# A change to a kernel

A Trainium2 kernel in raw Bass. Each change is traced through the code before it is run; then its result is given, and at the end why.

## The inputs

From the reference program:

~~~python
D_MODEL = 1024
BATCH = 1
SEQ = 512
DEPTH = 1
DA_HEADS = 8
DA_HEAD_DIM = 64
DA_V_DIM = 2 * DA_HEAD_DIM
DA_QK_W = DA_HEADS * 2 * DA_HEAD_DIM
DA_V_W = DA_HEADS * DA_V_DIM
Q_BLOCK = 128
DIL_PAIRS = ((128, 1), (512, 4), (2048, 16))
DIL_HEADS_PER_GROUP = 4
DIL_HEADS = DIL_HEADS_PER_GROUP * len(DIL_PAIRS)
DIL_HEAD_DIM = 64
DIL_W = DIL_HEADS * DIL_HEAD_DIM
DIL_OUT_W = DIL_HEADS_PER_GROUP * DIL_HEAD_DIM
N_BRANCH = 2
IN_COLS = 2 * DA_QK_W + DA_V_W + 3 * DIL_W + N_BRANCH * D_MODEL
ROPE_THETA = 500000.0
ROT_DIM = 16
D_FF = 2816
EPS = 1e-6
NEG = -1e30
DEPTH_2 = 2
N_EVEN = (DEPTH_2 + 1) // 2
N_ODD = DEPTH_2 // 2
ROPE_THETA_2 = 10000.0
BLOCK = 128
A_HEADS = 8
A_KV_HEADS = 2
A_GROUP = A_HEADS // A_KV_HEADS
A_HEAD_DIM = D_MODEL // 16
A_WINDOW = 128
A_WIDTH = A_HEADS * A_HEAD_DIM
A_KV_WIDTH = A_KV_HEADS * A_HEAD_DIM
B_WIDTH = D_MODEL // 2
POOL_WINDOWS = (2, 4, 8, 16)
B_GROUPS = len(POOL_WINDOWS)
B_GROUP_DIM = B_WIDTH // B_GROUPS
C_HEADS = 8
def setup_inputs(seed=0):
    out = dict(first_inputs(seed))
    for name, value in second_inputs(seed + 1).items():
        if name != "x":
            out[name + "_2"] = value
    return out
def setup_inputs(seed=0):
    import zlib
    import numpy as np
    out = dict(_drawn_inputs(seed))
    spreads = {}
    factors = {'g_post_ffn2': 3.168,
     'e_norm_mix_2': 6.667,
     'e_sink_2': 8.0,
     'e_pool_scale_2': 7.427,
     'o_norm_mix_2': 3.296,
     'o_g_cq_2': 21.602,
     'o_g_ckv_2': 59.238,
     'o_conv_b_2': 51.587,
     'o_lru_ba_2': 200.0,
     'o_lru_bx_2': 200.0,
     'norm_mlp_2': 9.907,
     'final_norm_2': 23.114}
    for name, (base, spread) in spreads.items():
        noise = np.random.default_rng([zlib.crc32(name.encode()), seed]).standard_normal(out[name].shape)
        drawn = base * np.exp(spread * noise) if base else spread * noise
        out[name] = __import__('jax').numpy.asarray(drawn.astype(out[name].dtype))
    for name, factor in factors.items():
        out[name] = (out[name] * factor).astype(out[name].dtype)
    return out
~~~

## The kernel

This version passes the check below. Parts that the changes do not touch are left out, as marked.

~~~python
import concourse.bass as bass
from concourse import mybir
from contextlib import ExitStack
import numpy as np
S = 512
D = 1024
KD = 8
FF1 = 2816
FF2 = 4096
EPS = 1e-6
NEG = -1e30
COLS = ["g_pre_ffn1:8", "g_post_ffn1:8", "g_pre_mix:8", "g_post_mix:8", "g_pre_ffn2:8", "g_post_ffn2:8",
# ... lines 13 to 28 left out
def stream_plan():
    plan = []
    def add(key, mat, k0, kts, c0, w):
        plan.append((key, mat, k0, kts, c0, w))
    def col(tag, mat, n, kt=8, k_from=0):
        for k0, m in groups(kt):
            add((tag, n, k0), mat, k_from + k0, m, n * 128, 128)
    def ffn(tag, gu, down):
        for half in range(2):
            for f in range(11):
                col(tag + "g" + str(half), gu + "g", half * 11 + f)
                col(tag + "u" + str(half), gu + "u", half * 11 + f)
            for n in range(8):
                col(tag + "d" + str(half), down, n, 11, half * 11)
# ... lines 43 to 81 left out
    mlp(0)
    col("ocq", "o_in_cq", 0)
# ... lines 84 to 89 stand in the diff
        col("oo", "o_out", n)
    mlp(1)
    return plan
def odd_order():
    def head(h):
        if h < 8:
            out.extend([(("uq", h, 0), "uq", 0, 2, h * 96, 96), (("ukn", h, 0), "ukn", 0, 1, h * 64, 128)])
    out = []
    head(0)
# ... lines 99 to 105 stand in the diff
class Said:
    def __init__(self, name, args, named):
        self.name, self.args, self.named, self.incs = name, args, named, []
    def then_inc(self, sem, n):
        self.incs.append((sem, n))
        return self
class Say:
    def matmul(self, *a, **k):
        return Said("matmul", a, k)
    def transpose(self, *a, **k):
        return Said("transpose", a, k)
    def activation(self, *a, **k):
        return Said("activation", a, k)
    def tensor_tensor(self, *a, **k):
        return Said("tensor_tensor", a, k)
    def tensor_scalar(self, *a, **k):
        return Said("tensor_scalar", a, k)
    def scalar_tensor_tensor(self, *a, **k):
        return Said("scalar_tensor_tensor", a, k)
# ... lines 125 to 128 left out
    def tensor_copy(self, *a, **k):
        return Said("tensor_copy", a, k)
    def stream_shuffle(self, *a, **k):
        return Said("stream_shuffle", a, k)
# ... lines 133 to 138 left out
class Queue:
    def __init__(self, sem, quiet=False):
        self.sem, self.n, self.items, self.seen, self.quiet = sem, 0, [], {}, quiet
    def __call__(self, fn, *waits, sig=None):
        ws = []
        for t in waits:
# ... lines 145 to 147 left out
            if self.seen.get(id(sem), 0) < val:
                self.seen[id(sem)] = val
                ws.append((sem, val))
# ... lines 151 to 165 left out
    def __init__(self, ap, free=()):
        self.ap, self.free = ap, tuple(free)
class Ring:
    def __init__(self, aps, free=()):
        self.slots = [a if isinstance(a, Slot) else Slot(a, free) for a in aps]
        self.i = 0
    def full(self):
        return all(s.free is None for s in self.slots)
    def take(self):
        n = len(self.slots)
        for _ in range(n):
            s = self.slots[self.i % n]
            self.i += 1
            if s.free is not None:
                s.was, s.free = s.free, None
                return s
        raise AssertionError("every buffer is in use")
class HL:
    def __init__(self, hi, lo, n):
        self.his, self.los, self.tok = [hi(k) for k in range(n)], [lo(k) for k in range(n)], [()] * n
    def hi(self, k):
        return self.his[k]
    def lo(self, k):
        return self.los[k]
def program(nc, t):
    f32, f32r, i32 = mybir.dt.float32, mybir.dt.float32r, mybir.dt.int32
    A = mybir.AluOpType
    F = mybir.ActivationFunctionType
    AX = mybir.AxisListType
    MUL, ADD, SUB, MAX, MIN = A.mult, A.add, A.subtract, A.max, A.min
# ... lines 196 to 198 left out
    with ctx:
        def sb(name, shape, dt=f32, where=ctx):
            return where.enter_context(nc.sbuf_tensor(name, shape, dt))
        def sem(name):
            return ctx.enter_context(nc.semaphore(name))
        pe = Queue(sem("s_pe"), quiet=True)
        act = Queue(sem("s_act"))
        dve = Queue(sem("s_dve"))
        pool_q = Queue(sem("s_pool"))
        def pool(fn, *waits):
            return pool_q(fn, (pool_q.sem, pool_q.n), *waits)
# ... lines 210 to 218 left out
        tmps = sb("tmps", [128, 4, S])
# ... lines 220 to 225 stand in the diff
        ident = sb("ident", [128, 128])
        ones = sb("ones", [128, 128])
        sm = sb("sm", [128, 64])
        banks = [ctx.enter_context(nc.psum_tensor(f"bank{i}", [128, 512], f32)) for i in range(8)]
        bank = [Slot(b[:, :]) for b in banks]
        G = Ring(bank[0:4])
        SB = Ring(bank[2:6])
        TB = Ring(bank[6:7])
        MB = Ring(bank[7:8])
        def share_banks(n):
            G.slots = bank[0:n]
        T = Ring([tmps[:, i, :] for i in range(4)])
        FT = Ring([ftmps[:, i, :] for i in range(2)])
        SSR = Ring([ssb[:, 0, :]])
        SMR = Ring([sm[:, 8 * i:8 * i + 8] for i in range(8)])
        def load(dst, src, *waits):
            s = sem(f"s_ld{load.n}")
            load.n += 1
            sp(lambda e: e.dma_start(dst, src).then_inc(s, 16), *waits)
            return (s, 16)
        load.n = 0
        offs, at = [], 0
        for _, _, _, kts, _, w in plan:
# ... lines 249 to 255 left out
        def fetch():
            c = state["raw"]
            state["raw"] += 1
            L = plan[c][3] * plan[c][5]
            i = c % NR
            src = t["stream"][offs[c]:offs[c] + 128 * L].rearrange("(p l) -> p l", p=128)
            sp(lambda e: e.dma_start(wraw[i][:, 0:L], src).then_inc(wsem[i], 16), *raw_free[i])
        def split():
            c = state["split"]
            state["split"] += 1
            L = plan[c][3] * plan[c][5]
# ... lines 267 to 285 left out
            def part(k, a=0, b=w):
                return (whi[j][:, k * w + a:k * w + b], wlo[j][:, k * w + a:k * w + b])
            def release(tok):
                w_free[j] = (tok,)
            return part, ready[c], release, plan[c][3]
        for _ in range(NR):
            fetch()
        def mm3(out, st, mv, waits, first, last, sig):
            (sh, sl), (mh, ml) = st, mv
            pe(lambda e: e.matmul(out, sh, mh, start=first, stop=False), *waits)
            pe(lambda e: e.matmul(out, sh, ml, start=False, stop=False))
            return pe(lambda e: e.matmul(out, sl, mh, start=False, stop=last), sig=sig)
        def feat(keys, X, ring=None, m=128, k_from=0):
# ... lines 299 to 313 left out
        def run(gen):
            while True:
                try:
                    next(gen)
                except StopIteration as s:
                    return s.value
# ... lines 320 to 345 left out
        token_major.guard = ()
        t_cols = load(cols[:, :], t["cols"])
# ... lines 348 to 350 left out
        def C(name, j=0, n=1):
            a = places[name][0] + j
            return cols[:, a:a + n]
        def DC(j, n=1):
            return dcols[:, j:j + n]
# ... lines 356 to 372 left out
        def column_sums(ss, tok, ring):
            b = ring.take()
            for i in range(4):
                p = pe(lambda e, i=i: e.matmul(b.ap[:, i:i + 1], ss.ap[:, i * 128:i * 128 + 128], ones[:, 0:1],
                                               start=True, stop=True), *b.was, *tok, sig=i == 3)
            ss.free = (p,)
            return b, p
        def spread(r, d, ring):
            b = ring.take()
            for i in range(4):
                p = pe(lambda e, i=i: e.matmul(b.ap[:, i * 128:i * 128 + 128], r[:, i:i + 1].to_broadcast([128, 128]),
                                               ident[:, :], start=True, stop=True), d, *b.was, sig=i == 3)
            return b, p
        def rstd(ss, tok, inv_n, ring=None):
            ring = ring or MB
            b, p = column_sums(ss, tok, ring)
            q = SMR.take()
            v = dve(lambda e: e.tensor_scalar(q.ap[:, 0:4], b.ap[:, 0:4], inv_n, EPS, MUL, ADD), p, *q.was)
            b.free = (v,)
            d = rsqrt(q.ap[:, 4:8], q.ap[:, 0:4], v)
            b, p = spread(q.ap[:, 4:8], d, ring)
# ... lines 394 to 401 stand in the diff
                if self.first:
                    self.tok = (act(lambda e: e.activation(self.ss.ap, src, F.Square), *waits, *self.ss.was),)
                    self.first = False
                    return self.tok[0]
                q = (ring or T).take()
                a = act(lambda e: e.activation(q.ap, src, F.Square), *waits, *q.was)
                d = dve(lambda e: e.tensor_tensor(self.ss.ap, self.ss.ap, q.ap, ADD), a, *self.tok)
                q.free = (d,)
                self.tok = (d,)
                return a
        class Scale:
            def __init__(self):
                self.stage, self.half = 2, 0
# ... lines 415 to 417 left out
            def step(self):
# ... lines 419 to 428 left out
                elif self.stage == 1:
                    b, p = spread(self.col, self.tcol, MB)
                    self.tok = act(lambda e: e.activation(rb[:, :], b.ap, F.Copy), p, (dve.sem, dve.n))
                    b.free = (self.tok,)
                self.stage = min(self.stage + 1, 2)
            def scaled(self, dst, b, *waits):
                assert self.stage == 2
                return dve(lambda e: e.tensor_tensor(dst, b, rb[:, :], MUL), self.tok, *waits)
        R = Scale()
        def to_parts(src, X, k, waits, free):
            a = act(lambda e: e.activation(X.hi(k), src, F.Copy), *waits, *free)
            d = dve(lambda e: e.tensor_tensor(X.lo(k), src, X.hi(k).bitcast(f32), SUB), a, *waits, *free)
            X.tok[k] = (a, d)
            return a, d
        H = HL(lambda k: hhi[:, k, :], lambda k: hlo[:, k, :], 8)
# ... lines 444 to 451 left out
        def post_norm(sy, gain, ytok, nxt, hfree, natural=False):
# ... lines 453 to 467 left out
                        g = pool(lambda e: e.tensor_tensor(xb[:, j, :], xb[:, j, :], q.ap, ADD), d, *x["tok"][j])
# ... lines 469 to 487 left out
        def residual(X, keys, nxt, hfree):
            sx = Sum()
            for n in range(8):
# ... lines 491 to 497 left out
                sx.add(x["buf"][:, n, :], d)
            if nxt:
# ... lines 500 to 506 stand in the diff
                alo = sb(tag + "alo", [128, 11, S], f32r, ph)
# ... lines 508 to 512 left out
                for half in range(2):
                    f = 0
                    if half == 0:
                        bg, bu = feat2((tag + "g0", 0, 0), (tag + "u0", 0, 0))
                        R.step()
                        b1, t1 = run(feat([(tag + "g0", 1, 0)], H))
                        R.step()
                        gate(ACTV, afree, bg, bu, bg.tok, bu.tok, 0)
# ... lines 521 to 526 stand in the diff
                        gate(ACTV, afree, bg, bu, tg, tu, f)
# ... lines 528 to 546 left out
        def gate(ACTV, afree, bg, bu, tg, tu, f):
# ... lines 548 to 551 left out
            d = R.scaled(u.ap, bu.ap, tu, *u.was)
            bu.free = (d,)
# ... lines 554 to 559 stand in the diff
            operand(j, lambda j: C("g_pre_ffn1", j), ())
        sx = Sum()
# ... lines 562 to 568 stand in the diff
        odhi = sb("odhi", [128, 2, S], f32r, mix)
        odlo = sb("odlo", [128, 2, S], f32r, mix)
        OA = HL(lambda k: oahi[:, k, :], lambda k: oalo[:, k, :], 8)
# ... lines 572 to 579 stand in the diff
        guard = (end, x["tok"][7][0])
        QK = Ring([qk[:, i, :] for i in range(8)], guard)
# ... lines 582 to 636 stand in the diff
                yield
# ... lines 638 to 645 left out
        def fill(n):
            for _ in range(n):
                if filler["gen"] is None:
                    return
                try:
                    next(filler["gen"])
                except StopIteration:
                    filler["gen"] = None
# ... lines 654 to 659 left out
        token_major.guard = (*x["tok"][7],)
# ... lines 661 to 666 stand in the diff
                yield from qk_tile(("ka", h, 0), H)
            for g in range(3):
                yield from qk_tile(("qd", 2 * g, 0), H)
                yield from qk_tile(("kd", 2 * g, 0), H)
        share_banks(2)
# ... lines 672 to 678 stand in the diff
                tb = T_ring.take()
                for i in range(m):
                    p = pe(lambda e, i=i, c=c, tb=tb: e.transpose(
                        tb.ap[:, i * 128:i * 128 + 128], src[:, (c + i) * 128:(c + i) * 128 + 128], ident[:, :]),
                        tok, *tb.was, sig=i == m - 1)
                a = act(lambda e, c=c, m=m, tb=tb: e.activation(
# ... lines 685 to 690 stand in the diff
            sl = slice(i * 128, i * 128 + 128)
            es, r = [EB.take(), EB.take()], SMR.take()
            bs = []
# ... lines 694 to 710 left out
            e0, e1 = es
            d = dve(lambda e: e.tensor_scalar(e0.ap, e0.ap, r.ap[:, 6:7], None, MUL), d)
# ... lines 713 to 764 stand in the diff
        vd_v = ya[:, 0:6, :].rearrange("p a b -> p (a b)").rearrange("p (t n) -> p t n", t=4)
        token_major.guard = (t_vafree,)
        share_banks(4)
        EB = Ring([eb[:, 768 * i:768 * i + 768] for i in range(4)], (t_vafree,))
# ... lines 769 to 776 left out
        def dil_unit(j, i):
# ... lines 778 to 802 left out
            d = dve(lambda e: e.reciprocal(r.ap[:, 3:4], r.ap[:, 2:3]), a)
# ... lines 804 to 816 stand in the diff
                p = pe(lambda e, kb=kb, vt=vt, c0=c0: e.matmul(
                    out.ap[rows, sl], vd_v[:, vt, c0:c0 + 64], et.ap[:, kb * 128:kb * 128 + 128],
                    start=kb == 0, stop=kb == 5), *toks, t_vd, *out.was, sig=kb == 5)
            et.free = (p,)
            if i == 3:
                hi, lo = odhi[rows, j // 2, :], odlo[rows, j // 2, :]
# ... lines 823 to 832 left out
        with ExitStack() as ph:
# ... lines 834 to 859 left out
            for n in range(8):
                b, tok = run(feat([("wo", n, 0)], MG))
                a = act(lambda e, n=n, b=b: e.activation(ya[:, n, :], b.ap, F.Copy), tok, *a_end)
                a2 = sy.add(ya[:, n, :], a)
# ... lines 864 to 869 left out
        end = ffn("f2", lambda j: DC(8 + j), lambda j: C("e_norm", j), natural=True)
        guard = (end, *x["tok"][7])
        with ExitStack() as ph:
            chi = sb("chi", [128, 8, S], f32r, ph)
            clo = sb("clo", [128, 8, S], f32r, ph)
# ... lines 875 to 887 stand in the diff
            up = [sb(f"up{i}", [128, PW], where=ph) for i in range(3)]
            t_ic = load(icnt[:, :, :], t["icnt"].partition_broadcast(128), *guard)
# ... lines 890 to 893 left out
            def window_means(z):
# ... lines 895 to 912 left out
                part, toks, release, _ = weights(("pool", 0, 0))
                for g in range(4):
# ... lines 915 to 919 left out
                    q.free = to_parts(q.ap, CAT, 4 + g, (d,), guard)
# ... lines 921 to 927 stand in the diff
            R.step()
            bs = [G.take() for _ in range(3)]
            part, toks, release, _ = weights(("ev", 0, 0))
            for tt in range(4):
# ... lines 932 to 937 stand in the diff
                    tok = mm3(bs[tt].ap[:, 0:128], (H.hi(k)[:, sl], H.lo(k)[:, sl]), part(k),
                              (*toks, *H.tok[k], *bs[tt].was), k == 0, k == 7, True)
                bs[tt].tok = tok
            release(tok)
            for tt in range(4):
                t_ve = act(lambda e: e.activation(ve[:, tt, :], bs[tt].ap[:, 0:128], F.Copy,
                                                  scale=R.col[:, tt:tt + 1]), bs[tt].tok, R.tcol, *guard)
# ... lines 945 to 954 left out
            def even_unit(n, c, i):
# ... lines 956 to 974 left out
                d = dve(lambda e: e.reciprocal(r.ap[:, 5:6], r.ap[:, 4:5]), d)
# ... lines 976 to 988 stand in the diff
                                                     start=kt == k0, stop=kt == k1 - 1),
                           *toks, t_ve, *out.was, sig=kt == k1 - 1)
                et.free = (p,)
                if i == 3:
                    hi, lo = chi[rows, n, :], clo[rows, n, :]
# ... lines 994 to 1002 left out
        def mlp(l, end, nxt):
            with ExitStack() as ph:
# ... lines 1005 to 1007 left out
                afree = (end, (dve.sem, dve.n), (act.sem, act.n), (pool_q.sem, pool_q.n))
# ... lines 1009 to 1039 left out
        end = mlp(0, end, lambda j: C("o_norm", j))
        guard = (end, (dve.sem, dve.n), (act.sem, act.n), (pool_q.sem, pool_q.n))
        with ExitStack() as ph:
            chi = sb("ohi", [128, 8, S], f32r, ph)
            clo = sb("olo", [128, 8, S], f32r, ph)
            CAT = HL(lambda k: chi[:, k, :], lambda k: clo[:, k, :], 8)
            cn = sb("cn", [128, 2, 3, S], f32r, ph)
            CQ = HL(lambda k: cn[:, 0, k, :], lambda k: cn[:, 1, k, :], 2)
            CKV = HL(lambda k: cn[:, 0, 2, :], lambda k: cn[:, 1, 2, :], 1)
# ... lines 1049 to 1056 stand in the diff
            xch = sb("xch", [128, 2, S], f32r, ph)
            yb = y["buf"]
            vo = yb[:, 0:4, :]
            fx = yb[:, 4:8, :]
# ... lines 1061 to 1101 stand in the diff
            d = dve(lambda e: e.tensor_tensor(z[1], z[0], C("lam", 0, 8), MIN), d)
            a = act(lambda e: e.activation(z[1], z[1], F.Exp), d)
# ... lines 1104 to 1111 left out
            d = dve(lambda e: e.tensor_tensor(z[3], z[3], z[1], MUL), d)
            d = dve(lambda e: e.tensor_scalar(z[3], z[3], 16.0, None, MUL), d)
# ... lines 1114 to 1147 stand in the diff
                b, tok = yield from feat([("xr", tl, 0)], H)
                a = R.scaled(xrp[:, 2:2 + S], b.ap, tok, *lstate["xrp"])
# ... lines 1150 to 1214 left out
                g = pool(lambda e: e.tensor_tensor(h0.ap, h0.ap, h1.ap, ADD), t0, t1)
                d = dve(lambda e: e.scalar_tensor_tensor(q.ap, q.ap, 0.5, h0.ap, MUL, MUL), d, g)
# ... lines 1217 to 1222 stand in the diff
                qs, ks = ensure(("oq", h)), ensure(("ok", h))
                sl = slice(i * 128, i * 128 + 128)
                rows = slice(64 * (h % 2), 64 * (h % 2) + 64)
                es, r, b = EB3.take(), SMR.take(), SB.take()
# ... lines 1227 to 1236 left out
                d = dve(lambda e: e.reciprocal(r.ap[:, 3:4], r.ap[:, 2:3]), a)
# ... lines 1238 to 1250 stand in the diff
                           *toks, t_vo, *out.was, sig=kt == 3)
                et.free = (p,)
                if i == 3:
                    hi, lo = chi[rows, h // 2, :], clo[rows, h // 2, :]
# ... lines 1255 to 1258 left out
            def stream_odd():
                for h in range(2):
                    yield from head(h)
# ... lines 1262 to 1268 stand in the diff
            filler["gen"] = stream_odd()
# ... lines 1270 to 1273 left out
            end = residual(CAT, lambda n: [("oo", n, 0)], lambda j: C("norm_mlp", 8 + j), (end_h,))
        sx = mlp(1, end, None)
        b, rt = rstd(sx.ss, sx.tok, 1.0 / D)
# ... lines 1277 to 1302 left out
def constants():
    r = np.arange(4)[:, None] + 4 * np.arange(128)[None, :]
    tok = r.reshape(-1)
# ... lines 1306 to 1313 left out
    tt = np.arange(S)
# ... lines 1315 to 1317 left out
    def tabs(half):
        inv = (10000.0 ** (-np.arange(half, dtype=np.float64) / half)).astype(np.float32)
        ang = (tt[:, None].astype(np.float32) * inv[None, :]).astype(np.float64)
# ... lines 1321 to 1324 left out
    sg = np.where(dim < 32, -1.0, 1.0)[:, None]
# ... lines 1326 to 1335 stand in the diff
    return np.concatenate([a, a + 32, a + 16, a + 48])
# ... lines 1337 to 1370 left out
    lru = np.zeros((4, 2, 2, 128, 128), f)
# ... lines 1372 to 1381 left out
    for _, mat, k0, kts, c0, n in plan:
# ... lines 1383 to 1391 left out
    for name, src in (("g_pre_ffn1", "g_pre_ffn1"), ("g_post_ffn1", "g_post_ffn1"), ("g_pre_mix", "g_pre_mix"),
                      ("g_post_mix", "g_post_mix"), ("g_pre_ffn2", "g_pre_ffn2"), ("g_post_ffn2", "g_post_ffn2"),
                      ("g_subln", "g_subln"), ("e_norm", "e_norm_mix_2"), ("pool_scale", "e_pool_scale_2"),
                      ("o_norm", "o_norm_mix_2"), ("g_cq", "o_g_cq_2"), ("g_ckv", "o_g_ckv_2"),
                      ("conv_w", "o_conv_w_2"), ("conv_b", "o_conv_b_2"), ("ba", "o_lru_ba_2"), ("bx", "o_lru_bx_2"),
                      ("lam", "o_lru_lambda_2"), ("norm_mlp", "norm_mlp_2"), ("final", "final_norm_2")):
# ... lines 1398 to 1400 left out
    inv = (500000.0 ** (-np.arange(0, 16, 2, dtype=np.float64) / 16)).astype(f)
# ... lines 1402 to 1427 left out
~~~

## The check

Each version is built for the chip and then run in the instruction-level simulator with its race detector on. The run must end, and the outputs must be finite and agree with the reference within bounds. A version can fail by a data race, a semaphore race, a deadlock, NaN or inf, wrong values, a read of memory that it has not written, or a refusal by the build. The simulator fills memory that was never written with NaN and refuses most reads of bytes that still belong to an earlier tile.

## Change 1, to the kernel above

~~~diff
--- before.py
+++ after.py
@@ -84,6 +84,7 @@
     col("ocq", "o_in_cq", 1)
     col("ockv", "o_in_ckv", 0)
     add(("okr", 0, 0), "o_in_kr", 0, 8, 0, 96)
+    col("xr", "o_in_xr", 0)
     add(("uv", 0, 0), "ukv_v", 0, 1, 0, 512)
     plan += odd_order()
     for n in range(8):
@@ -99,7 +100,9 @@
     head(1)
     for t in range(4):
         head(2 * t + 2)
-        out += [(("xr", t, 0), "o_in_xr", 0, 8, t * 128, 128), (("lru", t, 0), "lru", 4 * t, 4, 0, 128),
+        if t:
+            out.append((("xr", t, 0), "o_in_xr", 0, 8, t * 128, 128))
+        out += [(("lru", t, 0), "lru", 4 * t, 4, 0, 128),
                 (("xg", t, 0), "o_in_xg", 0, 8, t * 128, 128)]
         head(2 * t + 3)
     return out
@@ -220,6 +223,8 @@
         ftmps = sb("ftmps", [128, 2, S])
         ssb = sb("ssb", [128, 1, S])
         rb = sb("rb", [128, S])
+        rc = sb("rc", [128, S])
+        rs = sb("rs", [128, S])
         rcs = sb("rcs", [128, 8])
         cols = sb("cols", [128, ncols])
         dcols = sb("dcols", [128, 32])
@@ -394,8 +399,8 @@
             q.free = (p,)
             return b, p
         class Sum:
-            def __init__(self):
-                self.ss = SSR.take()
+            def __init__(self, ring=None):
+                self.ss = (ring or SSR).take()
                 self.tok = self.ss.was
                 self.first = True
             def add(self, src, *waits, ring=None):
@@ -500,7 +505,7 @@
                 R.begin(sx)
                 return tok
             return sx
-        def ffn(tag, gain_post, nxt, natural=False):
+        def ffn(tag, gain_post, nxt, natural=False, extra=None):
             ph = ExitStack()
             with ph:
                 ahi = sb(tag + "ahi", [128, 11, S], f32r, ph)
@@ -521,6 +526,8 @@
                         bu, tu = run(feat([(tag + "u0", 1, 0)], H))
                         gate(ACTV, afree, b1, bu, t1, tu, 1)
                         f = 2
+                        if extra:
+                            extra()
                     while f < 11:
                         bg, tg = run(feat([(tag + f"g{half}", half * 11 + f, 0)], H))
                         bu, tu = run(feat([(tag + f"u{half}", half * 11 + f, 0)], H))
@@ -554,6 +561,43 @@
             g = pool(lambda e: e.tensor_tensor(q.ap, q.ap, u.ap, MUL), a, d)
             u.free = (g,)
             q.free = to_parts(q.ap, ACTV, f, (g,), afree)
+        def rotary_and_lambda():
+            ang, kq = T.take(), T.take()
+            pi32 = rc[:, :].bitcast(i32)
+            t_pos = load(pi32, t["pos"].partition_broadcast(128))
+            d = dve(lambda e: e.tensor_copy(kq.ap, pi32), t_pos, *kq.was)
+            d = dve(lambda e: e.tensor_scalar(ang.ap, kq.ap, C("inv"), None, MUL), d, *ang.was)
+            TWO_PI = 2 * np.pi
+            c1 = 6.28125
+            c2 = float(np.float32(np.round((TWO_PI - c1) * 2 ** 20) / 2 ** 20))
+            c3 = float(np.float32(TWO_PI - c1 - c2))
+            MAGIC = 12582912.0
+            def table(dst, quarter, d):
+                d = dve(lambda e: e.tensor_scalar(kq.ap, ang.ap, 1.0 / TWO_PI, quarter, MUL, ADD), d)
+                d = dve(lambda e: e.tensor_scalar(kq.ap, kq.ap, MAGIC, None, ADD), d)
+                d = dve(lambda e: e.tensor_scalar(kq.ap, kq.ap, MAGIC, None, SUB), d)
+                src = ang.ap
+                for cc in (c1, c2, c3):
+                    d = dve(lambda e, cc=cc, src=src: e.scalar_tensor_tensor(dst, kq.ap, -cc, src, MUL, ADD), d)
+                    src = dst
+                if quarter:
+                    d = dve(lambda e: e.tensor_scalar(dst, dst, float(np.pi / 2), None, ADD), d)
+                d = dve(lambda e: e.tensor_scalar(dst, dst, 3.1415925, -3.1415925, MIN, MAX), d)
+                return act(lambda e: e.activation(dst, dst, F.Sin), d), d
+            t_rs, d = table(rs[:, :], 0.0, d)
+            t_rc, d = table(rc[:, :], 0.25, d)
+            t_rs = dve(lambda e: e.tensor_scalar(rs[:, :], rs[:, :], C("sign"), None, MUL), t_rs)
+            ang.free = kq.free = (d,)
+            q = SMR.take()
+            d = dve(lambda e: e.tensor_tensor(q.ap[:, 0:2], C("lamv", 0, 2), C("lamv", 2, 2), MUL), t_cols, *q.was)
+            b = G.take()
+            p = pe(lambda e: e.matmul(b.ap[:, 0:2], ones[:, :], q.ap[:, 0:2], start=True, stop=True), d, *b.was, sig=True)
+            a = act(lambda e: e.activation(q.ap[:, 2:4], b.ap[:, 0:2], F.Exp), p)
+            b.free = (a,)
+            d = dve(lambda e: e.tensor_tensor(q.ap[:, 4:5], q.ap[:, 3:4], q.ap[:, 2:3], SUB), a)
+            t_lam = dve(lambda e: e.tensor_scalar(DC(17), q.ap[:, 4:5], 0.2, None, SUB), d)
+            q.free = (t_lam,)
+            return t_rc, t_rs, t_lam
         y_free = [()]
         a_free = [()]
         for j in range(8):
@@ -562,7 +606,9 @@
         for j in range(8):
             sx.add(xa[:, j, :], t_x[j])
         R.begin(sx)
-        end = ffn("f1", lambda j: DC(j), lambda j: C("g_pre_mix", j))
+        early = []
+        end = ffn("f1", lambda j: DC(j), lambda j: C("g_pre_mix", j), extra=lambda: early.extend(rotary_and_lambda()))
+        t_rc, t_rs, t_lam = early
         mix = ExitStack()
         oahi = sb("oahi", [128, 8, S], f32r, mix)
         oalo = sb("oalo", [128, 8, S], f32r, mix)
@@ -572,8 +618,6 @@
         OD = HL(lambda k: odhi[:, k, :], lambda k: odlo[:, k, :], 2)
         att = ExitStack()
         qk = sb("qk", [128, 8, S], where=att)
-        rc = sb("rc", [128, S], where=att)
-        rs = sb("rs", [128, S], where=att)
         m0 = sb("m0", [128, 4, S], where=att)
         m12 = sb("m12", [128, 256], where=att)
         eb = sb("eb", [128, 3072], where=att)
@@ -582,55 +626,25 @@
         EB = Ring([eb[:, 512 * i:512 * i + 512] for i in range(6)], guard)
         t_m0 = load(m0[:, :, :], t["mask0"], *guard)
         t_m12 = load(m12[:, :], t["mask12"], *guard)
-        ang, kq = T.take(), T.take()
-        pi32 = rc[:, :].bitcast(i32)
-        t_pos = load(pi32, t["pos"].partition_broadcast(128), *guard)
-        d = dve(lambda e: e.tensor_copy(kq.ap, pi32), t_pos, *kq.was)
-        d = dve(lambda e: e.tensor_scalar(ang.ap, kq.ap, C("inv"), None, MUL), d, *ang.was)
-        TWO_PI = 2 * np.pi
-        c1 = 6.28125
-        c2 = float(np.float32(np.round((TWO_PI - c1) * 2 ** 20) / 2 ** 20))
-        c3 = float(np.float32(TWO_PI - c1 - c2))
-        MAGIC = 12582912.0
-        def table(dst, quarter, d):
-            d = dve(lambda e: e.tensor_scalar(kq.ap, ang.ap, 1.0 / TWO_PI, quarter, MUL, ADD), d)
-            d = dve(lambda e: e.tensor_scalar(kq.ap, kq.ap, MAGIC, None, ADD), d)
-            d = dve(lambda e: e.tensor_scalar(kq.ap, kq.ap, MAGIC, None, SUB), d)
-            src = ang.ap
-            for cc in (c1, c2, c3):
-                d = dve(lambda e, cc=cc, src=src: e.scalar_tensor_tensor(dst, kq.ap, -cc, src, MUL, ADD), d)
-                src = dst
-            if quarter:
-                d = dve(lambda e: e.tensor_scalar(dst, dst, float(np.pi / 2), None, ADD), d)
-            d = dve(lambda e: e.tensor_scalar(dst, dst, 3.1415925, -3.1415925, MIN, MAX), d)
-            return act(lambda e: e.activation(dst, dst, F.Sin), d), d
-        t_rs, d = table(rs[:, :], 0.0, d)
-        t_rc, d = table(rc[:, :], 0.25, d)
-        t_rs = dve(lambda e: e.tensor_scalar(rs[:, :], rs[:, :], C("sign"), None, MUL), t_rs)
-        ang.free = kq.free = (d,)
-        q = SMR.take()
-        d = dve(lambda e: e.tensor_tensor(q.ap[:, 0:2], C("lamv", 0, 2), C("lamv", 2, 2), MUL), t_cols, *q.was)
-        b = G.take()
-        p = pe(lambda e: e.matmul(b.ap[:, 0:2], ones[:, :], q.ap[:, 0:2], start=True, stop=True), d, *b.was, sig=True)
-        a = act(lambda e: e.activation(q.ap[:, 2:4], b.ap[:, 0:2], F.Exp), p)
-        b.free = (a,)
-        d = dve(lambda e: e.tensor_tensor(q.ap[:, 4:5], q.ap[:, 3:4], q.ap[:, 2:3], SUB), a)
-        t_lam = dve(lambda e: e.tensor_scalar(DC(17), q.ap[:, 4:5], 0.2, None, SUB), d)
-        q.free = (t_lam,)
         SH8 = [i + 8 if i < 8 else i - 8 if i < 16 else i for i in range(32)]
         SH16 = [(i + 16) % 32 for i in range(32)]
-        def rope(bank, tok, dst, dfree, ctab, stab, mask, lo=0, hi=128, tabs=(), ring=None, scale=True):
-            ring = ring or FT
-            r, s = ring.take(), ring.take()
-            a = dve(lambda e: e.tensor_tensor(r.ap[lo:hi, :], bank.ap[lo:hi, :], rb[lo:hi, :], MUL), tok, *r.was,
-                    R.tok) if scale else act(lambda e: e.activation(r.ap[lo:hi, :], bank.ap[lo:hi, :], F.Copy),
-                                             tok, *r.was)
-            d = dve(lambda e: e.stream_shuffle(s.ap[lo:hi, :], r.ap[lo:hi, :], mask), a, *s.was)
-            g = pool(lambda e: e.tensor_tensor(r.ap[lo:hi, :], r.ap[lo:hi, :], ctab, MUL), a, d, *tabs)
-            d = dve(lambda e: e.tensor_tensor(s.ap[lo:hi, :], s.ap[lo:hi, :], stab, MUL), d, *tabs)
-            d = dve(lambda e: e.tensor_tensor(dst, r.ap[lo:hi, :], s.ap[lo:hi, :], ADD), d, g, *dfree)
-            r.free = s.free = (d,)
-            return a, d
+        def rope(bank, tok, dst, dfree, ctab, stab, mask, lo=0, hi=128, tabs=(), scale=False):
+            r, s = FT.take(), FT.take()
+            src = bank.ap[lo:hi, :]
+            if scale:
+                d = dve(lambda e: e.tensor_tensor(dst, src, rb[lo:hi, :], MUL), R.tok, tok, *dfree)
+                src = dst
+                tok = d
+            d = dve(lambda e: e.tensor_tensor(r.ap[lo:hi, :], src, ctab, MUL), tok, *r.was, *tabs)
+            a = dve(lambda e: e.stream_shuffle(s.ap[lo:hi, :], src, mask), tok, *s.was)
+            g = pool(lambda e: e.tensor_tensor(s.ap[lo:hi, :], s.ap[lo:hi, :], stab, MUL), a, *tabs)
+            g = pool(lambda e: e.tensor_tensor(dst, r.ap[lo:hi, :], s.ap[lo:hi, :], ADD), d, *dfree)
+            r.free = s.free = (g,)
+            return a, g
+        def scale_tables(c, s):
+            while R.stage < 2:
+                R.step()
+            return (R.scaled(rc[:, :], rc[:, :], c), R.scaled(rs[:, :], rs[:, :], s))
         done = {}
         def qk_tile(key, X):
             while QK.full():
@@ -661,6 +675,7 @@
         va_v = va[:, :, :].rearrange("p a b -> p (a b)").rearrange("p (t n) -> p t n", t=4)
         run(token_major("va", 0, 4, 512, H, va_v, 0))
         t_va = run(token_major("va", 1, 4, 512, H, va_v, 512))
+        t_rc, t_rs = scale_tables(t_rc, t_rs)
         def stream_diff():
             for h in range(8):
                 yield from qk_tile(("qa", h, 0), H)
@@ -672,7 +687,8 @@
         filler["gen"] = stream_diff()
         SC = 64.0 ** -0.5
         heads = {}
-        def transposed(src, tok, nb, dst, T_ring):
+        def transposed(slot, tok, nb, dst, T_ring):
+            src = slot.ap
             toks = []
             for c in range(0, nb, 4):
                 m = min(4, nb - c)
@@ -685,6 +701,9 @@
                     dst.ap[:, c * 128:(c + m) * 128], tb.ap[:, 0:m * 128], F.Copy), p, *dst.was)
                 tb.free = (a,)
                 toks.append(a)
+                if c + m == nb:
+                    slot.free = (p,)
+                yield
             return p, toks
         def diff_unit(h, i):
             qs, ks = ensure(("qa", h, 0)), ensure(("ka", h, 0))
@@ -713,52 +732,65 @@
             d = dve(lambda e: e.scalar_tensor_tensor(e0.ap, e1.ap, r.ap[:, 7:8], e0.ap, MUL, ADD), d)
             r.free = e1.free = (d,)
             yield
+            et = T.take()
+            p, toks = yield from transposed(e0, d, 4, et, TB)
+            yield
             if i == 0:
                 heads[h] = MB.take()
             out = heads[h]
-            et = T.take()
-            p, toks = transposed(e0.ap, d, 4, et, TB)
-            e0.free = (p,)
-            yield
             for kt in range(4):
                 p = pe(lambda e, kt=kt: e.matmul(out.ap[:, sl], va_v[:, kt, h * 128:h * 128 + 128],
                                                  et.ap[:, kt * 128:kt * 128 + 128], start=kt == 0, stop=kt == 3),
                        *toks, t_va, *out.was, sig=kt == 3)
             et.free = (p,)
             if i == 3:
-                o = T.take()
-                a = act(lambda e: e.activation(o.ap, out.ap, F.Copy), p, *o.was)
-                out.free = (a,)
-                s = Sum()
-                s.add(o.ap, a)
-                yield
-                b, rt = rstd(s.ss, s.tok, 1.0 / 128, G)
-                d2 = dve(lambda e: e.scalar_tensor_tensor(o.ap, o.ap, DC(16), b.ap, MUL, MUL), rt, a)
-                b.free = (d2,)
-                o.free = to_parts(o.ap, OA, h, (d2,), (end, *x["tok"][7]))
+                late.append(subln(h, out, p))
+        def subln(h, out, p):
+            o = T.take()
+            a = act(lambda e: e.activation(o.ap, out.ap, F.Copy), p, *o.was)
+            out.free = (a,)
+            s = Sum()
+            s.add(o.ap, a)
+            yield
+            b, p = column_sums(s.ss, s.tok, G)
+            q = SMR.take()
+            v = dve(lambda e: e.tensor_scalar(q.ap[:, 0:4], b.ap[:, 0:4], 1.0 / 128, EPS, MUL, ADD), p, *q.was)
+            b.free = (v,)
+            d = rsqrt(q.ap[:, 4:8], q.ap[:, 0:4], v)
+            yield
+            b, rt = spread(q.ap[:, 4:8], d, G)
+            q.free = (rt,)
+            d = dve(lambda e: e.scalar_tensor_tensor(o.ap, o.ap, DC(16), b.ap, MUL, MUL), rt, a)
+            b.free = (d,)
+            o.free = to_parts(o.ap, OA, h, (d,), (end, *x["tok"][7]))
+        late = []
         def pipeline(units, n1, n2):
-            live = []
+            live = [None, None, None, None]
+            units = list(units)
             def advance(u):
-                try:
-                    next(u)
-                    return True
-                except StopIteration:
-                    return False
-            for u in units:
-                next(u)
-                live.append(u)
+                if u is not None:
+                    try:
+                        next(u)
+                    except StopIteration:
+                        pass
+            for u in units + [None] * 3:
+                live = [u] + live[:3]
+                advance(live[0])
                 fill(n1)
-                if len(live) > 1:
-                    next(live[-2])
-                if len(live) > 2:
-                    old = live.pop(0)
-                    while advance(old):
-                        fill(n2)
-            if len(live) > 1:
-                next(live[-1])
-            for old in live:
-                while advance(old):
-                    fill(n2)
+                advance(live[1])
+                advance(live[3])
+                for l in list(late):
+                    try:
+                        next(l)
+                    except StopIteration:
+                        late.remove(l)
+                advance(live[2])
+                fill(n2)
+                advance(live[2])
+            for l in late:
+                for _ in l:
+                    pass
+            late.clear()
         pipeline((diff_unit(h, i) for h in range(8) for i in range(4)), 1, 1)
         fill(10 ** 6)
         t_vafree = (pe.sem, pe.n)
@@ -804,13 +836,11 @@
             d = dve(lambda e: e.tensor_scalar(e0.ap[:, 0:768], e0.ap[:, 0:768], r.ap[:, 3:4], None, MUL), d)
             r.free = (d,)
             yield
+            et = EB.take()
+            p, toks = yield from transposed(e0, d, 6, et, TB)
             if i == 0:
                 outs[j] = MB.take()
             out = outs[j]
-            et = EB.take()
-            p, toks = transposed(e0.ap, d, 6, et, TB)
-            e0.free = (p,)
-            yield
             for kb in range(6):
                 g, vt = (0, kb) if kb < 4 else (kb - 3, i)
                 c0 = (4 * g + j) * 64
@@ -875,13 +905,13 @@
             CAT = HL(lambda k: chi[:, k, :], lambda k: clo[:, k, :], 8)
             qe = y["buf"][:, 0:5, :]
             ve = sb("ve", [128, 4, 128], where=ph)
-            c2t = sb("c2t", [128, S], where=ph)
-            s2t = sb("s2t", [128, S], where=ph)
+            et2 = sb("et2", [128, 2, 384], where=ph)
+            ET2 = Ring([et2[:, i, :] for i in range(2)], guard)
             mw = sb("mw", [128, 384], where=ph)
             eb2 = sb("eb2", [128, 3, 384], where=ph)
             EB2 = Ring([eb2[:, i, :] for i in range(3)], guard)
-            t_c2 = load(c2t[:, :], t["c2"], *guard)
-            t_s2 = load(s2t[:, :], t["s2"], *guard)
+            t_c2 = load(rc[:, :], t["c2"], *guard)
+            t_s2 = load(rs[:, :], t["s2"], *guard)
             t_mw = load(mw[:, :], t["maskw"], *guard)
             PW = 544
             icnt = sb("icnt", [128, 4, S], where=ph)
@@ -921,7 +951,7 @@
                 release(tok)
                 yield
             def q_rope(b, tok, n):
-                a, d = rope(b, tok, qe[:, n, :], guard, c2t[:, :], s2t[:, :], SH16, tabs=(t_c2, t_s2))
+                a, d = rope(b, tok, qe[:, n, :], guard, rc[:, :], rs[:, :], SH16, tabs=(t_c2, t_s2))
                 b.free = (a,)
                 done[("e", n)] = d
             bk, tk = run(feat([("ek", 0, 0)], H))
@@ -932,6 +962,7 @@
                 sl = slice(tt * 128, tt * 128 + 128)
                 if tt == 3:
                     R.step()
+                    t_c2, t_s2 = scale_tables(t_c2, t_s2)
                     q_rope(bk, tk, 4)
                     bs.append(G.take())
                 for k in range(8):
@@ -976,13 +1007,12 @@
                 d = dve(lambda e: e.tensor_scalar(es.ap[:, 0:w], es.ap[:, 0:w], r.ap[:, 5:6], None, MUL), d)
                 r.free = (d,)
                 yield
+                et = ET2.take()
+                p, toks = yield from transposed(es, d, k1 - k0, et, TB)
+                yield
                 if i == 0:
                     eouts[h] = MB.take()
                 out = eouts[h]
-                et = T.take()
-                p, toks = transposed(es.ap, d, k1 - k0, et, TB)
-                es.free = (p,)
-                yield
                 for kt in range(k0, k1):
                     p = pe(lambda e, kt=kt: e.matmul(out.ap[rows, sl], ve[:, kt, 64 * c:64 * c + 64],
                                                      et.ap[:, (kt - k0) * 128:(kt - k0 + 1) * 128],
@@ -1049,8 +1079,6 @@
             kr = sb("kr", [96, S], where=ph)
             qh = sb("qh", [96, 3, S], where=ph)
             kh = sb("kh", [96, 3, S], where=ph)
-            c3t = sb("c3t", [96, S], where=ph)
-            s3t = sb("s3t", [96, S], where=ph)
             eb3 = sb("eb3", [128, 3, S], where=ph)
             xrp = sb("xrp", [128, S + 4], where=ph)
             lt = sb("lt", [128, 5, S], where=ph)
@@ -1061,41 +1089,9 @@
             QH = Ring([qh[:, i, :] for i in range(3)], guard)
             KH = Ring([kh[:, i, :] for i in range(3)], guard)
             EB3 = Ring([eb3[:, i, :] for i in range(3)], guard)
-            t_c3 = load(c3t[:, :], t["c3"], *guard)
-            t_s3 = load(s3t[:, :], t["s3"], *guard)
+            t_c3 = load(rc[64:96, :], t["c3"], *guard)
+            t_s3 = load(rs[64:96, :], t["s3"], *guard)
             zpad = pool(lambda e: e.memset(xrp[:, :], 0.0), *guard)
-            b0, t0 = run(feat([("ocq", 0, 0)], H))
-            R.step()
-            b1, t1 = run(feat([("ocq", 1, 0)], H))
-            R.step()
-            bv, tv = run(feat([("ockv", 0, 0)], H))
-            bkr, tkr = run(feat([("okr", 0, 0)], H, m=96))
-            def latent(bs, gains, X):
-                s, qs = Sum(), []
-                for b, tok in bs:
-                    q = T.take()
-                    d = R.scaled(q.ap, b.ap, tok, *q.was)
-                    b.free = (d,)
-                    s.add(q.ap, d, ring=FT)
-                    qs.append(q)
-                b, rt = rstd(s.ss, s.tok, 1.0 / (128 * len(bs)))
-                for n, q in enumerate(qs):
-                    d = dve(lambda e: e.scalar_tensor_tensor(q.ap, q.ap, gains[n], b.ap, MUL, MUL), rt)
-                    q.free = to_parts(q.ap, X, n, (d,), guard)
-                b.free = (d,)
-            latent([(b0, t0), (b1, t1)], [C("g_cq", 0), C("g_cq", 1)], CQ)
-            a, t_kr = rope(bkr, tkr, kr[64:96, :], guard, c3t[64:96, :], s3t[64:96, :], SH16, 64, 96, (t_c3, t_s3))
-            bkr.free = (a,)
-            latent([(bv, tv)], [C("g_ckv")], CKV)
-            part, toks, release, _ = weights(("uv", 0, 0))
-            for tt in range(4):
-                b = G.take()
-                sl = slice(tt * 128, tt * 128 + 128)
-                tok = mm3(b.ap, (CKV.hi(0)[:, sl], CKV.lo(0)[:, sl]), part(0), (*toks, *CKV.tok[0], *b.was),
-                          True, True, True)
-                t_vo = act(lambda e, tt=tt, b=b: e.activation(vo[:, tt, :], b.ap, F.Copy), tok, *guard)
-                b.free = (t_vo,)
-            release(tok)
             w = fx[:, 3, :]
             z = [w[:, 8 * i:8 * i + 8] for i in range(5)]
             d = dve(lambda e: e.tensor_scalar(z[0], C("lam", 0, 8), -1.0, None, MUL), *guard)
@@ -1114,34 +1110,36 @@
             d = dve(lambda e: e.tensor_scalar(z[0], z[0], 0.0, 8.0, MAX, MUL), d)
             d = dve(lambda e: e.tensor_tensor(DC(24, 8), z[0], z[3], ADD), d)
             t_sp = dve(lambda e: e.tensor_scalar(DC(16, 8), DC(24, 8), -1.0, None, MUL), d)
-            def head(h):
-                while QH.full() or KH.full():
-                    yield
-                q, k = QH.take(), KH.take()
-                part, toks, release, _ = weights(("uq", h, 0))
-                b = G.take()
-                for kk in range(2):
-                    tok = mm3(b.ap[0:96, :], part(kk), (CQ.hi(kk), CQ.lo(kk)), (*toks, *CQ.tok[kk], *b.was),
-                              kk == 0, kk == 1, kk == 1)
-                release(tok)
-                a1 = act(lambda e: e.activation(q.ap[0:64, :], b.ap[0:64, :], F.Copy), tok, *q.was)
-                a2, d = rope(b, tok, q.ap[64:96, :], q.was, c3t[64:96, :], s3t[64:96, :], SH16, 64, 96,
-                             (t_c3, t_s3), scale=False)
-                b.free = (a2,)
-                q.tok = (a1, d)
-                done[("oq", h)] = q
-                yield
-                part, toks, release, _ = weights(("ukn", h, 0))
-                b = G.take()
-                tok = mm3(b.ap, part(0), (CKV.hi(0), CKV.lo(0)), (*toks, *CKV.tok[0], *b.was), True, True, True)
-                release(tok)
-                a1 = act(lambda e: e.activation(k.ap[0:64, :], b.ap[0:64, :], F.Copy), tok, *k.was)
-                b.free = (a1,)
-                a2 = act(lambda e: e.activation(k.ap[64:96, :], kr[64:96, :], F.Copy), t_kr, *k.was)
-                k.tok = (a1, a2)
-                done[("ok", h)] = k
-                yield
+            b0, t0 = run(feat([("ocq", 0, 0)], H))
+            R.step()
+            b1, t1 = run(feat([("ocq", 1, 0)], H))
+            R.step()
+            bv, tv = run(feat([("ockv", 0, 0)], H))
+            bkr, tkr = run(feat([("okr", 0, 0)], H, m=96))
             LT = Ring([lt[:, i, :] for i in range(5)] + [fx[:, i, :] for i in range(4)], (t_sp, *guard))
+            def latent(bs, gains, X):
+                s, qs = Sum(LT), []
+                for b, tok in bs:
+                    q = T.take()
+                    d = R.scaled(q.ap, b.ap, tok, *q.was)
+                    b.free = (d,)
+                    s.add(q.ap, d, ring=FT)
+                    qs.append(q)
+                yield
+                b, p = column_sums(s.ss, s.tok, MB)
+                r = SMR.take()
+                v = dve(lambda e: e.tensor_scalar(r.ap[:, 0:4], b.ap[:, 0:4], 1.0 / (128 * len(bs)), EPS, MUL, ADD),
+                        p, *r.was)
+                b.free = (v,)
+                d = rsqrt(r.ap[:, 4:8], r.ap[:, 0:4], v)
+                yield
+                b, rt = spread(r.ap[:, 4:8], d, MB)
+                r.free = (rt,)
+                for n, q in enumerate(qs):
+                    d = dve(lambda e: e.scalar_tensor_tensor(q.ap, q.ap, gains[n], b.ap, MUL, MUL), rt)
+                    q.free = to_parts(q.ap, X, n, (d,), guard)
+                b.free = (d,)
+                yield
             XC = HL(lambda k: xch[:, 0, :], lambda k: xch[:, 1, :], 1)
             lstate = {"xrp": (zpad,), "xc": guard}
             def lru(tl):
@@ -1217,6 +1215,54 @@
                 h0.free = h1.free = xg.free = (d,)
                 q.free = to_parts(q.ap, CAT, 4 + tl, (d,), guard)
                 yield
+            lat = [latent([(b0, t0), (b1, t1)], [C("g_cq", 0), C("g_cq", 1)], CQ),
+                   latent([(bv, tv)], [C("g_ckv")], CKV)]
+            next(lat[0])
+            next(lat[1])
+            first = lru(0)
+            for _ in range(2):
+                next(first)
+                next(lat[0])
+                next(lat[1])
+            a, t_kr = rope(bkr, tkr, kr[64:96, :], guard, rc[64:96, :], rs[64:96, :], SH16, 64, 96,
+                           (t_c3, t_s3), True)
+            bkr.free = (a,)
+            part, toks, release, _ = weights(("uv", 0, 0))
+            for tt in range(4):
+                b = G.take()
+                sl = slice(tt * 128, tt * 128 + 128)
+                tok = mm3(b.ap, (CKV.hi(0)[:, sl], CKV.lo(0)[:, sl]), part(0), (*toks, *CKV.tok[0], *b.was),
+                          True, True, True)
+                t_vo = act(lambda e, tt=tt, b=b: e.activation(vo[:, tt, :], b.ap, F.Copy), tok, *guard)
+                b.free = (t_vo,)
+            release(tok)
+            def head(h):
+                while QH.full() or KH.full():
+                    yield
+                q, k = QH.take(), KH.take()
+                part, toks, release, _ = weights(("uq", h, 0))
+                b = G.take()
+                for kk in range(2):
+                    tok = mm3(b.ap[0:96, :], part(kk), (CQ.hi(kk), CQ.lo(kk)), (*toks, *CQ.tok[kk], *b.was),
+                              kk == 0, kk == 1, kk == 1)
+                release(tok)
+                a1 = act(lambda e: e.activation(q.ap[0:64, :], b.ap[0:64, :], F.Copy), tok, *q.was)
+                a2, d = rope(b, tok, q.ap[64:96, :], q.was, rc[64:96, :], rs[64:96, :], SH16, 64, 96,
+                             (t_c3, t_s3))
+                b.free = (a1, a2)
+                q.tok = (a1, d)
+                done[("oq", h)] = q
+                yield
+                part, toks, release, _ = weights(("ukn", h, 0))
+                b = G.take()
+                tok = mm3(b.ap, part(0), (CKV.hi(0), CKV.lo(0)), (*toks, *CKV.tok[0], *b.was), True, True, True)
+                release(tok)
+                a1 = act(lambda e: e.activation(k.ap[0:64, :], b.ap[0:64, :], F.Copy), tok, *k.was)
+                b.free = (a1,)
+                a2 = act(lambda e: e.activation(k.ap[64:96, :], kr[64:96, :], F.Copy), t_kr, *k.was)
+                k.tok = (a1, a2)
+                done[("ok", h)] = k
+                yield
             SC3 = 96.0 ** -0.5
             oouts = {}
             def odd_unit(h, i):
@@ -1238,13 +1284,12 @@
                 d = dve(lambda e: e.tensor_scalar(es.ap, es.ap, r.ap[:, 3:4], None, MUL), d)
                 r.free = (d,)
                 yield
+                et = T.take()
+                p, toks = yield from transposed(es, d, 4, et, TB)
+                yield
                 if i == 0:
                     oouts[h] = MB.take()
                 out = oouts[h]
-                et = T.take()
-                p, toks = transposed(es.ap, d, 4, et, TB)
-                es.free = (p,)
-                yield
                 for kt in range(4):
                     p = pe(lambda e, kt=kt: e.matmul(out.ap[rows, sl], vo[:, kt, h * 64:h * 64 + 64],
                                                      et.ap[:, kt * 128:kt * 128 + 128], start=kt == 0, stop=kt == 3),
@@ -1262,7 +1307,7 @@
                 for tl in range(4):
                     if tl < 3:
                         yield from head(2 * tl + 2)
-                    yield from lru(tl)
+                    yield from lru(tl) if tl else first
                     if tl < 3:
                         yield from head(2 * tl + 3)
             share_banks(2)
@@ -1326,10 +1371,8 @@
     out["c2"] = np.tile(c[i], (2, 1)).astype(np.float32)
     out["s2"] = np.tile(s[i] * sg, (2, 1)).astype(np.float32)
     c, s = tabs(16)
-    c3, s3 = np.ones((96, S)), np.zeros((96, S))
-    c3[64:] = np.concatenate([c, c])
-    s3[64:] = np.concatenate([-s, s])
-    out["c3"], out["s3"] = c3.astype(np.float32), s3.astype(np.float32)
+    out["c3"] = np.concatenate([c, c]).astype(np.float32)
+    out["s3"] = np.concatenate([-s, s]).astype(np.float32)
     return out
 def head_order():
     a = np.arange(16)
~~~

### Trace

1. Hunks in order.
- `stream_plan` / `odd_order`: chunk `("xr",0,0)` moves ahead of `("uv",0,0)`.
- `rc`, `rs` become permanent [128,512] buffers; `att` loses its pair.
- `Sum(ring=None)`; `ffn(..., extra)`, called after two gates of half 0.
- `rotary_and_lambda` moves into f1: `rc`, `rs`, two T slots, one SMR slot, one G bank, DC(17).
- `rope` rewritten: DVE reads the bank directly and Pool finishes. New `scale_tables`.
- `transposed` becomes a generator that frees its source slot; `subln` goes to `late`; `pipeline` gets four places.
- Diff, dil, even and odd units: `MB.take()` moves after the transposes; `et2`/`ET2` is new.
- Even and odd rotary tables load into `rc`/`rs`; c3/s3 shrink to 32 rows.
- Odd phase: softplus constants come first, `latent` is a generator, `lru(0)` starts early, `head` uses the new `rope`.

2. Stream order. Printed uses: ocq0, ocq1, ockv, okr, then `first = lru(0)` with `feat([("xr", tl, 0)], H)`, then `weights(("uv", 0, 0))`. The plan now reads okr, xr0, uv, then heads 0 and 1, head 2, lru0, xg0, head 3. `stream_odd` gives head 0, head 1, head 2, the rest of `first`, head 3: the same. For t=1 the plan keeps xr1, lru1, xg1. Could the two `next(first)` calls already reach the lru chunk, before uv? The yields of `feat` and `lru` are left out; the printed lines do not show it.

3. `rotary_and_lambda`. After gates 0 and 1, are banks and T slots available? The four G banks were bg, bu, b1 and the second bu; gating gives each back, so `b = G.take()` finds one and the matmul waits `*b.was`. `ang`, `kq` take two of four T slots and are freed within the call. `rc` is written by the `t_pos` DMA before anything else uses it, so the dropped guard protected nothing here: the buffer aliases no phase. kq's copy waits `t_pos`. Table `rs` goes first; table `rc` overwrites the position integers only after that chain, by token `d`. The sign multiply waits the Sin token. DC(17) is outside DC(0..15) used as post gains. Closed.

4. `Scale` before table use. `scale_tables` steps until stage 2, then `R.scaled(rc[:, :], rc[:, :], c)` on DVE waits `R.tok` and the table token. `rb` is replaced only after `(dve.sem, dve.n)`, and every printed reader of `rb` is a DVE instruction. Multiplying both tables by the per-token factor gives q·(c·r)+shuffle(q)·(s·r), equal to the old value. The names `t_rc`, `t_rs` are rebound in `program` before `stream_diff` is created. In the even phase the tt==3 place scales `t_c2`, `t_s2` before the first `q_rope`. No second scaling occurs, since each phase reloads.

5. `rope`, scale=False. DVE multiplies PSUM `src` by `ctab`, then shuffles `src` into s; one PSUM tensor input each, which the PSUM page of the Trainium skill allows for VectorE. Pool multiplies s by `stab` after `a`, then adds r and s into dst after `d`; all in SBUF, so Pool never touches PSUM. The `pool` wrapper waits its own previous count, so s is complete. Is the bank freed too soon by `a` alone? The count of `a` on the DVE semaphore needs the increment of `d` as well, so both reads are done.

6. `rope`, scale=True for kr. DVE writes dst = src·rb; r and s both read dst. Could the Pool add overwrite dst before the shuffle has read it? The preceding Pool multiply waits `a`, and the add waits that Pool count and `d`. Both readers are finished. All operands start at partition 64: `kr`, `rc`, `rs`, `rb`, r, s. c3/s3 are 32 rows and land in rows 64:96. Closed.

7. `head`: ACT reads `b.ap[0:64]` while DVE reads `b.ap[64:96]`; previously both were ACT. Is that a bank conflict? The PSUM page says accesses in different quadrants of one bank may coincide; quadrants 0 and 1 against quadrant 2. `b.free = (a1, a2)` covers both before PE rewrites it. Closed by that rule.

8. `rc`/`rs` reuse. Even loads wait `guard = (end, *x["tok"][7])`. The attention rope's DVE multiply feeds the Pool add, PE reads its result, and all of f2 follows; the last table reads lie behind `end`. Odd loads wait DVE, ACT and Pool counts. Closed.

9. `pipeline` by hand. Trip 0: u0 once. Trip 1: u1 first, u0 second. Trip 2: u2, u1, then u0 twice. Trip 3: u3, u2, u0's fifth, then u1 twice. Five advances per unit. Diff: transposed(4) yields once, then one more yield, then the output. Dil: transposed(6) yields twice (m=4, m=2), then output. Even and odd: one plus one. With one yield before the softmax each needs exactly five; the early part is left out, though removing the i==3 yield into `late` fits five. Last diff unit enters at trip 31 and outputs at trip 34, the final one; `late` is then drained.

10. Slots at a middle trip. Diff EB: new unit 2, previous 2, older e0 1: 5 of 6. T: the output frees `et` before the next takes one, plus `o`: 2 of 4. Dil EB, at one score slot per unit: three scores and one `et`, 4 of 4; live[3] frees `et` before live[2] takes another. EB2 and EB3: 3 of 3, freed by the last transposed chunk. ET2: 1 held after the swap. Each transpose writes `dst` after `*dst.was`.

11. MB, one slot. At i==3 `late.append(subln(...))` is followed in the same trip by `next(l)`, which copies the bank and sets `out.free`; the next head takes it a trip later. One `subln` lives for three trips against four per head, so the single SSR slot is free. Even, dil and odd frees at i==3 lie in left-out lines that are unchanged.

12. Odd start. b0, b1, bv, bkr fill four G banks; the latents' first steps free three, so xr0 has one. T: three q slots held, one free for whatever `lru` takes. `Sum(LT)` waits `ss.was`, which includes `t_sp`, so the constants in `fx[:, 3, :]` are finished. MB is freed after each `column_sums` and after each spread user before the other latent takes it; third `next` ends at the final yield, without StopIteration. `CQ` and `CKV` tokens are set before uv and heads.

13. Space: the attention sum is unchanged and odd loses as much as it gains; even grows 3 KiB, the ffn phases 4 KiB. The full total cannot be formed.

14. Weighing. No printed line gives a fault. The riskiest new access is the Pool write of dst over bytes the shuffle reads, closed by the Pool wait on `a`. Remaining doubt lies in the unseen yields of `lru` and of the unit heads, and in the ACT/DVE sharing of a bank. The forecast is that it passes.

Verdict before the run: it passes the check (chance of passing: 77 in 100).

### Result

The version passed the check.

## Why change 1 passed

A near version failed with a data race:

~~~text
PsumBankConflict: PSUM bank conflict (core 0): PE WRITE(bank0) and the earlier Activation READ(bank0) both use PSUM bank 0, partitions 0-31, and nothing orders them: the earlier instruction is Activation instruction #978 and engine PE is only synchronized with Activation instructions through #977.
Prior Instruction I-3454 : ACT Activation wait:S[s_pe]>=837 out=[dt.float32@qh_set+512:[[1536, 64], [1, 512]]] in=[dt.float32@bank0_set:[[512, 64], [1, 512]], 0, 1, 0] func=ActivationFunctionType.Copy  update:S[s_act]++1
[cut]
~~~

From that version to this one:

~~~diff
--- before.py
+++ after.py
@@ -1250,5 +1250,5 @@
                 a2, d = rope(b, tok, q.ap[64:96, :], q.was, rc[64:96, :], rs[64:96, :], SH16, 64, 96,
                              (t_c3, t_s3))
-                b.free = (a2,)
+                b.free = (a1, a2)
                 q.tok = (a1, d)
                 done[("oq", h)] = q
~~~

The fragile place is `head`'s projection bank. ACT copies `b.ap[0:64, :]` (`a1`) and `rope` reads `b.ap[64:96, :]`. Before change 1, `rope(..., scale=False)` made its first read with `act(...)`, issued after `a1`. The returned `a2` was then a later count on `s_act`, so `b.free = (a2,)` covered `a1`.

The new `rope` returns `a`, the DVE `stream_shuffle`. That token covers DVE's earlier multiply on the same bank but says nothing about ACT's `a1`. `b.free = (a1, a2)` makes the next PE writer, through `*b.was`, wait for both engines.

The near version kept `b.free = (a2,)`. Its message names an Activation Copy of 64 partitions from `bank0_set` into `qh_set+512`, which is `a1`, as instruction #978. PE was synchronized only through #977, one short. The PE writer itself is not printed; it is likely a later matmul that took bank 0 from `G`.

The PSUM page of the Trainium skill gives the rule: engines touching one bank and quadrant must be ordered. The message applies it to partitions 0-31. ACT and DVE reading together is no conflict, since rows 0-63 and 64-95 are different quadrants.

On a chip. No chip run of this version is shown, and a pass in the simulator leaves that open.

The trace in hindsight. The forecast was right. Step 7 decided it: "`b.free = (a1, a2)` covers both before PE rewrites it", which is exactly the line the near version lacked. It noted that both reads were ACT before, but not that the old `a2` token therefore covered `a1`. Step 14 ranked the Pool write of `dst` as riskiest, though it kept the bank sharing as a doubt.

Step 2 left `lru`'s yields open, step 3's return of the `bg` banks and step 11's other MB frees rest on left-out lines, step 9 inferred the early yield, and step 13 formed no total. The pass settles these for the build and the simulator run.

To carry over. When a helper's returned token moves from one engine to another, check every caller that frees a PSUM bank by that token: reads on the first engine that were covered by its count now need their own token, unless something else orders them before the bank's next writer.
